# A change to a kernel

A Trainium2 kernel in Tile for eight cores. Each change is traced through the code before it is run; then its result is given, and at the end why.

## The inputs

From the reference program:

~~~python
D_MODEL = 1024
BATCH = 1
SEQ = 1024
DEPTH = 2
GRID_W = 64
CTX_LEN = 256
D_MIX = D_MODEL
D_RET = D_MIX // 2
D_RWKV = D_MIX - D_RET
HEAD_DIM = 64
N_RET_HEADS = D_RET // HEAD_DIM
N_RWKV_HEADS = D_RWKV // HEAD_DIM
RET_CHUNK = 128
LORA_W = 64
LORA_A = 64
SHIFT_K = 3
D_SHIFT = 3 * D_RWKV + LORA_W + LORA_A
D_IN = 4 * D_RET + D_SHIFT + D_RWKV
ROPE_BASE = 10000.0
NORM_EPS = 1e-6
RWKV_GN_EPS = 64e-5
IN_SPLITS = [D_RET, 2 * D_RET, 3 * D_RET, 4 * D_RET, 4 * D_RET + D_SHIFT]
RWKV_SPLITS = [D_RWKV, 2 * D_RWKV, 3 * D_RWKV, 3 * D_RWKV + LORA_W]
kernel_name = 'hymba_retention_rwkv7_prefix_dit'
~~~

The reference program's inputs, by name, type and shape, before any split over the cores:

~~~text
x: bfloat16 [1, 1024, 1024]
c: bfloat16 [1, 1024]
ctx: bfloat16 [1, 256, 1024]
c_ctx: bfloat16 [1024]
norm_w: bfloat16 [2, 1024]
w_mod: bfloat16 [2, 1024, 3072]
b_mod: bfloat16 [2, 3072]
w_in: bfloat16 [2, 1024, 4224]
ret_log_gamma: bfloat16 [2, 2, 8]
ret_norm_w: bfloat16 [2, 512]
rwkv_shift_w: bfloat16 [2, 3, 1664]
rwkv_w0: bfloat16 [2, 2, 512]
rwkv_w2: bfloat16 [2, 2, 64, 512]
rwkv_a0: bfloat16 [2, 2, 512]
rwkv_a2: bfloat16 [2, 2, 64, 512]
rwkv_k_k: bfloat16 [2, 512]
rwkv_k_a: bfloat16 [2, 512]
rwkv_r_k: bfloat16 [2, 8, 64]
rwkv_ln_w: bfloat16 [2, 512]
rwkv_ln_b: bfloat16 [2, 512]
w_out: bfloat16 [2, 1024, 1024]
final_norm_w: bfloat16 [1024]
~~~

## The kernel

This version passes the check below. Parts that the changes do not touch are left out, as marked.

~~~python
import math
import ml_dtypes
import numpy as np
import concourse.bass as bass
from concourse import mybir
from concourse.kernels.custom_comms.mesh import (
    tile_mesh_allgather_device,
    tile_mesh_alltoall_device,
)
from concourse.libnrt import PhysicalAddress
from concourse.replica_groups import get_dma_mask_from_physical, logical_to_physical_core_id
BF = mybir.dt.bfloat16
F32 = mybir.dt.float32
ACT = mybir.ActivationFunctionType
OP = mybir.AluOpType
ALL = ("core_a", "core_b", "hbm")
GROUPS = [list(range(8))]
L = 2
NCH = 20
DECAY = -0.5 * math.exp(-0.5)
def input_shard_spec():
    return {
# ... lines 23 to 38 left out
def _constants():
# ... lines 40 to 59 left out
    def two(f, b=None):
        return np.concatenate([f, f if b is None else b], 0).astype(np.float64)
    cols["mxn"] = -two(lo & b16)
    cols["mxt"] = -two(up & b16)
# ... lines 64 to 75 left out
    for k, v in cols.items():
        off[k] = (p, p + v.shape[1])
        p += v.shape[1]
        parts.append(v)
    cst = np.concatenate(parts, 1).astype(ml_dtypes.bfloat16)
# ... lines 81 to 92 left out
    for k, v in f.items():
        foff[k] = (p, p + v.shape[1])
        p += v.shape[1]
        fparts.append(v)
    fc = np.concatenate(fparts, 1).astype(ml_dtypes.bfloat16)
# ... lines 98 to 104 left out
def kernel(tc, ins, outs):
# ... lines 106 to 115 left out
    ) as pa, tc.psum_pool(name="pb", bufs=2) as pb, tc.psum_pool(name="pz", bufs=2) as pz:
        def A(dt=F32):
            return pa.tile([128, 512 if dt == F32 else 1024], dt, name="A", tag="A")
        def B(dt=F32):
            return pb.tile([128, 512 if dt == F32 else 1024], dt, name="B", tag="B")
        def Zt():
            return pz.tile([128, 512], F32, name="Z", tag="Z")
        mm = nc.tensor.matmul
        V, S, G = nc.vector, nc.scalar, nc.gpsimd
        load = {"a": 0.0, "v": 0.0}
        box = {}
        def cost(e, n):
            load[e] += 60 + 1.04 * n if e == "v" else 80 + 0.83 * n
        def evac(o, i, n=512, e=None):
            if e is None:
                e = "a" if load["a"] <= load["v"] else "v"
            cost(e, n)
            if e == "a":
                return S.copy(o, i)
            return V.tensor_copy(o, i)
        def sync_after(a, b):
            tc.add_manual_dep(a.ins, b.ins.name, mybir.DependencyInfo(mybir.DependencyClass.Sync, mybir.DependencyReason.DATA), reason="order")
        def after(a, b):
            tc.add_manual_dep(a.ins, b.ins.name, mybir.DependencyInfo(mybir.DependencyClass.NoSync, mybir.DependencyReason.DATA), reason="order")
        cst = cp.tile([128, cst_np.shape[1]], BF, name="cst")
        r0t = cp.tile([30, 128], BF, name="r0t")
        rows = cp.tile([36, 128], BF, name="rows")
        crow = cp.tile([16, 128], BF, name="crow")
        wm = cp.tile([128, L, 8, 384], BF, name="wm", tag="wo")
        xs = cp.tile([128, 1024], BF, name="xs", tag="xs")
        cs_ = cp.tile([32, 1024], BF, name="cs_", tag="cs_")
        SD, GD, AD = nc.sync.dma_start, nc.gpsimd.dma_start, nc.scalar.dma_start
# ... lines 148 to 159 left out
        def load_wi(l, js, dep=None):
            if wi[l] is None:
                wi[l] = cp.tile([128, 8, 640], BF, name=f"wi{l}", tag="wi")
# ... lines 163 to 172 left out
        def load_wo(l, dep=None):
            wo[l] = cp.tile([128, 8, 1024], BF, name=f"wo{l}", tag="wo")
            for h in range(2):
                x = SD(out=wo[l][64 * h : 64 * h + 64],
                   in_=ins["w_out"][l, 512 * h : 512 * h + 512, :].rearrange("(r p) n -> p r n", p=64))
                if dep is not None:
                    sync_after(x, dep)
        V.memset(rows[:], 0.0)
        sw = ins["rwkv_shift_w"]
        def both(v, src):
            GD(out=rows[2 * v : 2 * v + 2, :].rearrange("p (d f) -> p d f", d=2),
               in_=src.unsqueeze(1).to_broadcast([2, 2, 64]))
        w2 = cp.tile([65, L, 128], BF, name="w2")
        xb = cp.tile([128, L, 128], BF, name="xb")
        lgb = cp.tile([128, 4], BF, name="lgb")
# ... lines 188 to 206 left out
        def C(k, p0=0, p1=128):
            return cst[p0:p1, CO[k][0] : CO[k][1]]
        ident = C("id")
        def const(v, name):
            t = cp.tile([128, 1], F32, name=name)
            V.memset(t[:], v)
            return t
        eps6 = const(1e-6, "eps6")
        epsm = const(1e-6, "epsm")
        V.memset(epsm[64:128], 64e-5)
        b10 = const(10.0 * math.log(2.0), "b10")
        one1 = cp.tile([128, 128], BF, name="one1")
        V.memset(one1[:], 1.0 / 1024)
        cth = cp.tile([16, 128], F32, name="cth")
        csl = cp.tile([16, 128], BF, name="csl")
        S.activation(cth[:], crow[:], ACT.Tanh, scale=0.5)
        ch_ = cp.tile([16, 128], F32, name="ch_")
        V.tensor_scalar(ch_[:], cth[:], 0.5, 0.5, OP.mult, OP.add)
        V.tensor_tensor(csl[:], ch_[:], crow[:], OP.mult)
        pst = B(BF)
        nc.tensor.transpose(pst[:, 0:16], csl[:], ident[0:16, 0:16])
        cT = cp.tile([128, 16], BF, name="cT")
        V.tensor_copy(cT[:], pst[:, 0:16])
        pst2 = B(BF)
        nc.tensor.transpose(pst2[:, 0:30], r0t[:], ident[0:30, 0:30])
        vec0 = cp.tile([128, 30], F32, name="vec0")
        V.tensor_copy(vec0[:], pst2[:, 0:30])
        md, scl, shb = [None] * L, [None] * L, [None] * L
        def adaln(l):
            mds = cp.tile([128, 3, 2], F32, name=f"mds{l}")
            pm = B()
            for m in range(3):
                for k in range(8):
                    mm(pm[:, 2 * m : 2 * m + 2], lhsT=wm[:, l, k, m * 128 : m * 128 + 128], rhs=cT[:, k::8],
                       start=(k == 0), stop=(k == 7))
            box["mds"] = V.tensor_tensor(mds[:], pm[:, 0:6].rearrange("p (m d) -> p m d", d=2),
                            vec0[:, 3 * l : 3 * l + 3].unsqueeze(2).to_broadcast([128, 3, 2]), OP.add)
            m = cp.tile([128, 8, 6], F32, name=f"md{l}")
            tile_mesh_allgather_device(
                tc, m[:], mds[:].rearrange("p m d -> p (m d)"), "R p f -> S p R f", replica_groups=GROUPS
            )
            md[l] = m[:].rearrange("p r (m d) -> p (r m) d", m=3)
            scl[l] = cp.tile([128, 8, 2], F32, name=f"scl{l}")
            V.scalar_tensor_tensor(scl[l][:], md[l][:, 8:16, :], 1.0,
                                   vec0[:, 6 + 8 * l : 14 + 8 * l].unsqueeze(2).to_broadcast([128, 8, 2]),
                                   OP.add, OP.mult)
            shb[l] = cp.tile([128, 8, 2], BF, name=f"shb{l}")
            V.tensor_copy(shb[l][:], md[l][:, 0:8, :])
        adaln(0)
        xT = cp.tile([128, 8, 160], F32, name="xT")
        hsC = cp.tile([128, 8, 32], BF, name="hsC")
        hsA = cp.tile([128, 8, 64], BF, name="hsA")
        hsB = cp.tile([128, 8, 64], BF, name="hsB")
        hC = cp.tile([128, 8, 8, 32], BF, name="hC")
        hA = cp.tile([128, 8, 8, 64], BF, name="hA")
        hB = cp.tile([128, 8, 8, 64], BF, name="hB")
        rsx = cp.tile([128, 160], F32, name="rsx")
        b3 = cp.tile([128, 2], F32, name="b3")
        hx = cp.tile([128, 160], BF, name="hx")
        W = 1283
        xP = wp.tile([128, W], BF, name="xP")
        def new_u():
            box["u"] = wp.tile([128, 8, 160], F32, name="u", tag="KR")
            box["sqx"] = wp.tile([128, 8, 160], BF, name="sqx", tag="qk")
        new_u()
        for h in range(4):
            p = A(BF)
            for k in range(2):
                kt = 2 * h + k
                nc.tensor.transpose(p[:, k * 160 : k * 160 + 32], cs_[:, kt * 128 : kt * 128 + 128], ident[0:32, 0:32])
                nc.tensor.transpose(p[:, k * 160 + 32 : k * 160 + 160], xs[:, kt * 128 : kt * 128 + 128], ident)
            pv = p[:, 0:320].rearrange("p (a b) -> p a b", a=2)
            V.tensor_copy(xT[:, 2 * h : 2 * h + 2, :], pv)
            S.activation(box["sqx"][:, 2 * h : 2 * h + 2, :], xT[:, 2 * h : 2 * h + 2, :], ACT.Square)
        def lnexp():
            return S.preload_act_table_set("natural_log_exp_and_others")
        def warm(n, rhs):
            p = Zt()
            for _ in range(n):
                mm(p[:], lhsT=one1[:], rhs=rhs, start=True, stop=True)
        def norm_x(t0):
            p = B()
            for k in range(8):
                mm(p[:, t0:160], lhsT=one1[:], rhs=box["sqx"][:, k, t0:160], start=(k == 0), stop=(k == 7))
            S.activation(rsx[:, t0:160], p[:, t0:160], ACT.Ln, bias=eps6[:])
            S.activation(rsx[:, t0:160], rsx[:, t0:160], ACT.Exp, scale=-0.5)
        def gathers(*triples):
            with tc.collective(replica_groups=GROUPS, shared_outs=[o for o, _, _ in triples], sems=len(triples)) as cc:
                incs = [cc.remote_dma_broadcast_einops(o, i, remote_sem=sem, repeat=pat)
                        for (o, i, pat), sem in zip(triples, cc.sems)]
                for (o, _, _), inc, sem in zip(triples, incs, cc.sems):
                    cc.wait_inc(sem, inc, acquire=[o])
        def scale_u(l, j):
            S.mul(box["u"][:, j, 32:160], xT[:, j, 32:160], scl[l][:, j, 0:1])
            G.tensor_scalar(box["u"][:, j, 0:32], xT[:, j, 0:32], scl[l][:, j, 1:2], None, OP.mult)
        def norm_h(l):
            norm_x(0)
            if l == 0:
                x = V.tensor_tensor(box["u"][:], xT[:], rsx[:].unsqueeze(1).to_broadcast([128, 8, 160]), OP.mult)
                after(x, box["mds"])
            def mul(dst, a, b):
                if l == 0:
                    d = 1 if a == 0 else 0
                    return V.tensor_tensor(dst[:], box["u"][:, :, a:b], scl[l][:, :, d : d + 1].to_broadcast([128, 8, b - a]), OP.mult)
                return V.tensor_tensor(dst[:], box["u"][:, :, a:b], rsx[:, a:b].unsqueeze(1).to_broadcast([128, 8, b - a]), OP.mult)
            warm(6, box["sqx"][:].rearrange("p a b -> p (a b)")[:, 0:512])
            mul(hsC, 0, 32)
            mul(hsA, 32, 96)
            x = mul(hsB, 96, 160)
            p, pb3 = B(), A()
            for src, c0, n in ((hsC, 0, 32), (hsA, 32, 64), (hsB, 96, 64)):
                for k in range(8):
                    mm(p[:, c0 : c0 + n], lhsT=wi[l][:, k, 384:512], rhs=src[:, k, :], start=(k == 0), stop=(k == 7))
            for k in range(8):
                mm(pb3[:, 0:2], lhsT=wi[l][:, k, 384:512], rhs=shb[l][:, k, :], start=(k == 0), stop=(k == 7))
            V.tensor_copy(b3[:], pb3[:, 0:2])
            V.tensor_scalar(hx[:, 0:32], p[:, 0:32], b3[:, 1:2], None, OP.add)
            V.tensor_scalar(hx[:, 32:160], p[:, 32:160], b3[:, 0:1], None, OP.add)
            gathers(
                (hC[:], hsC[:], "R p k f -> S p R k f"),
                (xP[:, 1:257].rearrange("p (r f) -> p r f", r=8), hx[:, 0:32], "R p f -> S p R f"),
                (xP[:, 258:1282].rearrange("p (r f) -> p r f", r=8), hx[:, 32:160], "R p f -> S p R f"),
                (hA[:], hsA[:], "R p k f -> S p R k f"),
                (hB[:], hsB[:], "R p k f -> S p R k f"),
            )
            warm(10, hsB[:].rearrange("p k f -> p (k f)"))
            return x
        pl0 = lnexp()
        last_h = norm_h(0)
        first_h = last_h
        late = []
        fc = cp.tile([128, fc_np.shape[1]], BF, name="fc")
        late.append(SD(out=fc[:], in_=d_fc[:]))
        rope = cp.tile([128, 2, 1024], BF, name="rope")
        late.append(SD(out=rope[:], in_=d_rope[:]))
        late.append(SD(out=wm[:, 1], in_=ins["w_mod"][1, :, :].rearrange("(k p) n -> p k n", p=128)))
        def FC(k, p0=0, p1=128):
            return fc[p0:p1, FO[k][0] : FO[k][1]]
        dummy = cp.tile([128, 1], BF, name="dummy")
        gate_op = G.tensor_copy(dummy[:], hsB[:, 7, 63:64])
        rkP = wp.tile([128, W], BF, name="rkP")
        vP = wp.tile([128, W], BF, name="vP")
        addT = wp.tile([128, 1280], BF, name="addT")
        gate = wp.tile([128, 1280], BF, name="gate")
        txw = wp.tile([65, 1280], BF, name="txw")
        XTE = wp.tile([128, NCH, 80], BF, name="XTE")
        X2F = wp.tile([128, NCH, 80], BF, name="X2F")
        O1 = wp.tile([128, NCH, 64], BF, name="O1")
        O2 = wp.tile([128, NCH, 64], BF, name="O2")
        Y1 = wp.tile([128, NCH, 64], BF, name="Y1")
        ZN = wp.tile([128, NCH, 64], BF, name="ZN")
        mixT = wp.tile([128, 8, 160], BF, name="mixT")
        got = wp.tile([128, 8, 160], BF, name="got")
# ... lines 360 to 362 left out
        pst = B(BF)
        nc.tensor.transpose(pst[:, 0:36], rows[:], ident[0:36, 0:36])
        vec = cp.tile([128, 36], F32, name="vec")
        with tc.issue_after(last_h.ins):
            V.tensor_copy(vec[:], pst[:, 0:36])
        lg = cp.tile([128, 4], F32, name="lg")
        lgd = cp.tile([128, 2], F32, name="lgd")
        T = []
        def tables(l):
            t = {}
            def mk(name, shape, dt=BF):
                t[name] = cp.tile(shape, dt, name=f"{name}_{l}")
                return t[name]
            def v(i):
                return vec[:, 2 * i + l : 2 * i + l + 1]
            def vs(b, i):
                return vec[:, b + 3 * l + i : b + 3 * l + i + 1]
            drk, dx, dv = mk("drk", [128, 3, 128]), mk("dx", [128, 3, 128]), mk("dv", [128, 3, 128])
            hv = mk("hv", [128, 4], F32)
            X = V if l == 0 else G
# ... lines 383 to 408 left out
        def ret_tables(l):
            t = T[l]
            def mk(name, shape, dt=BF):
                t[name] = cp.tile(shape, dt, name=f"{name}_{l}")
                return t[name]
            lf, lb = lg[:, 2 * l : 2 * l + 1], lg[:, 2 * l + 1 : 2 * l + 2]
            dm, d2 = mk("dm", [128, 128]), cp.tile([128, 2, 128], F32, name="d2", tag="d2")
# ... lines 416 to 431 left out
        def flat(name):
            tag = free.pop(0)
            o = wp.tile([128, 1280], BF, name=name, tag=tag)
            held[name] = tag
            return o
        def mat(name):
            tag = free.pop(0)
            held[name] = tag
            return wp.tile([128, NCH, 64], BF, name=name, tag=tag)
        def drop(*names):
            for n in names:
                free.append(held.pop(n))
        SEGS = [(0, 256), (256, 512), (768, 512)]
        CG = [(0, 4), (4, 8), (12, 8)]
        def bc(k, n, w=64):
            return C(k).unsqueeze(1).to_broadcast([128, n, w])
        def chv(x):
            return x[:].rearrange("p (c t) -> p c t", t=64)
        def layer(l):
            t = T[l]
            last = l == L - 1
            def vv(i):
                return vec[:, 2 * i + l : 2 * i + l + 1]
            bia = wp.tile([128, 5, 2], F32, name="bia")
            def bias(j):
                p = B()
                for k in range(8):
                    mm(p[:, 0:2], lhsT=wi[l][:, k, j * 128 : j * 128 + 128], rhs=shb[l][:, k, :], start=(k == 0), stop=(k == 7))
                V.tensor_copy(bia[:, j], p[:, 0:2])
            def steps(j, fin, which=(0, 1, 2)):
                for i in which:
                    h, n = ((hC, 256), (hA, 512), (hB, 512))[i]
                    p = B()
                    for k in range(8):
# ... lines 466 to 469 left out
                        if k == 7:
                            fin(i, p[:, 0:n].rearrange("p (r f) -> p r f", r=8), n,
                                bia[:, j, (1 if i == 0 else 0) : (2 if i == 0 else 1)])
                        yield
            def gemm(j, fin, which=(0, 1, 2)):
                for _ in steps(j, fin, which):
                    pass
            queue = []
            def fill(n, pin=None):
                box["pin"] = pin
                for _ in range(n):
                    while queue:
                        try:
                            next(queue[0])
                            break
                        except StopIteration:
                            queue.pop(0)
                box["pin"] = None
            def view(tile, i, c0, l0):
                if i == 0:
                    return tile[:, c0 : c0 + 256].rearrange("p (r f) -> p r f", r=8)
                return tile[:, l0 : l0 + 1024].rearrange("p (r f) -> p r f", r=8)[:, :, 64 * (i - 1) : 64 * i]
            def to_buf(dst, c0, l0, engs):
                def fin(i, p, n, b):
                    cost(engs[i], n)
                    if engs[i] == "v":
                        box["ev"] = V.tensor_scalar(view(dst, i, c0, l0), p, b, None, OP.add)
                    else:
                        box["ev"] = S.activation(view(dst, i, c0, l0), p, ACT.Identity, bias=b)
                return fin
            def convs(seg, *args):
                tok0, n = seg
                b = tok0 + (1 if tok0 < 256 else 2)
                for tap in range(3):
                    for ps, p0, lhs, c0, src, r0, rev in args:
                        w = src[r0 : r0 + 64, b + tap - 1 : b + tap - 1 + n].rearrange("p (c t) -> p c t", t=64)
                        if rev:
                            w = w[:, :, ::-1]
                        mm(ps[p0 : p0 + 64, 0:n], lhsT=lhs[r0 : r0 + 64, tap, c0 : c0 + 64], rhs=w,
                           start=(tap == 0), stop=(tap == 2))
            def prod(Lf, Rf, fin, n=64, add=None, f=()):
                groups = CG if n <= 64 else [(5 * i, 5) for i in range(4)] if n <= 100 else [(4 * i, 4) for i in range(5)]
                for gi, (c0, per) in enumerate(groups):
                    p = A()
                    if add is not None:
                        mm(p[:, 0 : per * n], lhsT=ident, rhs=add(c0, per), start=True, stop=False)
                    for i in range(per):
                        for d in range(2):
                            q = slice(64 * d, 64 * d + 64)
                            o = p[q, i * n : i * n + n]
                            rr = Rf(c0 + i, d, q)
                            if len(rr.shape) == 3:
                                o = o.rearrange("p (a b) -> p a b", a=rr.shape[1])
                            x = mm(o, lhsT=Lf(c0 + i, d, q), rhs=rr, start=add is None, stop=add is None or i == per - 1)
                    fin(c0, per, p[:, 0 : per * n].rearrange("p (c t) -> p c t", t=n))
                    box["lastp"] = x
                    fill(f[gi] if gi < len(f) else 0, x)
            def M(x):
                return lambda c, d, q: x[q, c]
            def into(o, e=None):
                return lambda c0, n, p: evac(o[:, c0 : c0 + n], p, 64 * n, e)
            def P(o, Lm, Rm, e=None):
                prod(M(Lm), M(Rm), into(o, e))
                return o
            def mask(o, k, sl=None):
                def fin(c0, n, p):
                    cost("v", 64 * n)
                    V.tensor_tensor(o[:, c0 : c0 + n], p, bc(k, n), OP.mult)
                return fin
            tanhs = []
            e1x = wp.tile([128, NCH, 65], BF, name="e1x", tag="e1x")
            V.memset(e1x[:, :, 0:1], 1.0)
            tha = flat("tha")
            for sg in SEGS:
                a, n = sg
                p, pa2 = A(), A()
                convs(sg, (p, 0, t["dx"], 0, xP, 0, False), (pa2, 0, t["dx"], 0, xP, 64, False),
                      (pa2, 64, t["dx"], 64, xP, 64, True))
                tanhs.append(S.activation(txw[0:64, a : a + n], p[0:64, 0:n], ACT.Tanh))
                tanhs.append(S.activation(tha[:, a : a + n], pa2[:, 0:n], ACT.Tanh, scale=0.5, bias=t["hv"][:, 2:3]))
            lw = flat("lw")[:].rearrange("p (a b) -> p a b", b=128)
            for a, n in SEGS:
                p = A()
                for i in range(n // 128):
                    mm(p[:, i * 128 : i * 128 + 128], lhsT=txw[:, a + i * 128 : a + i * 128 + 128], rhs=w2[:, l], start=True, stop=True)
                thz = wp.tile([128, 512], F32, name="thz", tag="f", bufs=3)
                tanhs.append(S.activation(thz[:, 0:n], p[:, 0:n], ACT.Tanh, scale=0.5))
# ... lines 557 to 562 left out
            if l == 0:
                for x in late:
                    sync_after(x, box["ev"])
            else:
                load_wo(l, dep=box["ev"])
            ei = flat("ei")
            pc_ = wp.tile([128, NCH], F32, name="pcd")
            for a, n in SEGS:
                p = A()
                for i in range(n // 128):
                    c = a // 128 + i
                    mm(p[0:64, i * 128 : i * 128 + 128], lhsT=lw[:, c, 0:64], rhs=C("tif"), start=True, stop=True)
                    mm(p[64:128, i * 128 : i * 128 + 128], lhsT=lw[:, c, 64:128], rhs=C("tib"), start=True, stop=True)
                pv = p[:, 0:n].rearrange("p (c t) -> p c t", t=64)
                cs = slice(a // 64, (a + n) // 64)
# ... lines 578 to 583 left out
            for sg in SEGS:
                a, n = sg
                pk, pr = A(), A()
                convs(sg, (pk, 0, t["drk"], 0, rkP, 64, False), (pr, 64, t["drk"], 64, rkP, 0, True),
                      (pk, 64, t["drk"], 64, rkP, 64, True), (pr, 0, t["drk"], 0, rkP, 0, False))
                V.tensor_copy(k2[:, a : a + n], pk[:, 0:n])
                S.activation(sq[:, a : a + n], pk[:, 0:n], ACT.Square, scale=vv(1))
                evac(r2[:, a : a + n], pr[:, 0:n], n, "v" if a == 256 else "a")
            pl_ = lnexp()
            for x in tanhs:
                after(pl_, x)
            with tc.issue_after(pl_.ins):
                rn = flat("rn")
                for a, n in SEGS:
                    p = A()
                    mm(p[:, 0:n], lhsT=C("ob"), rhs=sq[:, a : a + n], start=True, stop=True)
                    lnt = wp.tile([128, 512], F32, name="lnt", tag="f", bufs=3)
                    S.activation(lnt[:, 0:n], p[:, 0:n], ACT.Ln, scale=float(2.0**20))
# ... lines 602 to 604 left out
            qk = wp.tile([128, 1280], BF, name="qk", tag="qk")
            gh = wp.tile([128, 1280], BF, name="gh")
            def fin_gate(i, p, n, b):
                c0, w = (0, 256) if i == 0 else (256 + 512 * (i - 1), 512)
                box["gl"] = S.activation(view(gh, i, 0, 256), p, ACT.Identity, bias=b)
            gmul = []
            def silu(lo, hi):
                n = hi - lo
                gm = wp.tile([128, 512], BF, name="gm", tag="gm", bufs=3)
                e = wp.tile([128, 512], F32, name="ge", tag="f", bufs=3)
                V.tensor_scalar(gm[:, 0:n], gh[:, lo:hi], -80.0, None, OP.max)
                S.activation(e[:, 0:n], gm[:, 0:n], ACT.Exp, scale=-1.0)
                S.activation(e[:, 0:n], e[:, 0:n], ACT.Ln, bias=1.0)
                S.activation(gm[:, 0:n], e[:, 0:n], ACT.Exp, scale=-1.0)
                gmul.append((lo, hi, gm))
            gemm(0, to_buf(qk, 0, 256, "aaa"))
            bias(4)
            gemm(4, to_buf(vP, 1, 258, "aaa"), (0,))
            if not last:
                gemm(1, fin_gate, (0,))
            queue.append(steps(4, to_buf(vP, 1, 258, "aaa"), (1, 2)))
# ... lines 626 to 633 left out
            KR = wp.tile([128, NCH, 2, 64], BF, name="KR", tag="KR")
# ... lines 635 to 656 left out
            def kr0(c, d, q):
                return KR[q, c, 0]
            def kr(c, d, q):
                return KR[q, c].rearrange("p a b -> p (a b)")
            load["a"] = load["v"] = 0.0
            XN, Ar = mat("XN"), mat("Ar")
            BT, HT = mat("BT"), mat("HT")
            XT = XTE[:, :, 0:64]
            BG = wp.tile([128, NCH, 2, 64], BF, name="BG")
            BH, GT = BG[:, :, 0, :], BG[:, :, 1, :]
            def fin_two(o1, m1, o2, m2):
                def fin(c0, n, p):
                    cost("v", 64 * n)
                    V.tensor_tensor(o1[:, c0 : c0 + n], p[:, :, 0:64], bc(m1, n), OP.mult)
                    evac(o2[:, c0 : c0 + n], p[:, :, 64:128], 64 * n, "a")
                    G.tensor_tensor(o2[:, c0 : c0 + n], o2[:, c0 : c0 + n], bc(m2, n), OP.mult)
                return fin
            def fin_a(c0, n, p):
                cost("v", 64 * n)
                V.tensor_tensor(XN[:, c0 : c0 + n], p, bc("mxn", n), OP.mult)
                evac(Ar[:, c0 : c0 + n], p, 64 * n, "a")
            def small(o):
                return lambda c0, n, p: evac(o[:, c0 : c0 + n], p, 16 * n, "v")
            prod(kr0, M(bt), fin_a)
            prod(M(bt), kr, fin_two(XT, "mxt", GT, "mi"), n=128)
            S1 = wp.tile([128, NCH, 16], BF, name="S1")
            S2 = wp.tile([128, NCH, 16], BF, name="S2")
            S3 = wp.tile([128, NCH, 16], BF, name="S3")
            X2T, F1 = X2F[:, :, 0:64], X2F[:, :, 64:80]
            def fin_x2(c0, n, p):
                cost("v", 16 * n)
                evac(X2T[:, c0 : c0 + n], p[:, :, 0:64], 64 * n)
                V.tensor_tensor(F1[:, c0 : c0 + n], p[:, :, 64:80], bc("e16", n, 16), OP.add)
# ... lines 690 to 698 left out
            KB = wp.tile([128, NCH, 128], BF, name="KB")
            def toks(src, dst):
                for c0, n in CG:
                    p = A()
                    for i in range(n):
                        for d in range(2):
                            q = slice(64 * d, 64 * d + 64)
                            mm(p[q, i * 64 : i * 64 + 64], lhsT=src(c0 + i, d, q), rhs=ident[q, q], start=True, stop=True)
                    evac(dst[:, c0 : c0 + n], p[:, 0 : 64 * n].rearrange("p (a b) -> p a b", b=64), 64 * n)
            t1 = flat("t1")[:, 0:1024]
            t2 = flat("t2")[:, 0:1024]
            G.tensor_tensor(t1, qk[:, 256:1280], rope[:, 0], OP.mult)
            for h in range(2):
                p = A()
                hs = slice(512 * h, 512 * h + 512)
                mm(p[:], lhsT=C("rot"), rhs=qk[:, 256 + 512 * h : 768 + 512 * h], start=True, stop=True)
                evac(t2[:, hs], p[:], 512, "a")
                G.tensor_tensor(t2[:, hs], t2[:, hs], rope[:, 1, hs], OP.mult)
# ... lines 717 to 730 left out
            def fin_t16(c0, n, p):
                cost("v", 64 * n)
                V.tensor_tensor(T16T[:, c0 : c0 + n].rearrange("p c (b j) -> p c b j", b=4),
                                p.unsqueeze(2).to_broadcast([128, n, 4, 16]),
                                C("m16").rearrange("p (b j) -> p b j", b=4).unsqueeze(1).to_broadcast([128, n, 4, 16]), OP.mult)
# ... lines 736 to 739 left out
            vPr = wp.tile([64, W], BF, name="vPr", tag="vPr")
            V.tensor_copy(vPr[:, 641:1283], vP[64:128, 0:642][:, ::-1])
            S.copy(vPr[:, 0:641], vP[64:128, 642:1283][:, ::-1])
            for c0, n in CG:
                p = A()
                for i in range(n):
                    b = (c0 + i) * 64 + (1 if c0 < 4 else 2)
                    for tap in range(3):
                        mm(p[0:64, i * 64 : i * 64 + 64], lhsT=vP[64:128, b + tap - 1 : b + tap + 63],
                           rhs=t["dv"][64:128, tap, 0:64], start=(tap == 0), stop=(tap == 2))
                        s0 = W - 1 - (b + 62 + tap)
                        mm(p[64:128, i * 64 : i * 64 + 64], lhsT=vPr[0:64, s0 : s0 + 64],
                           rhs=t["dv"][0:64, tap, 0:64], start=(tap == 0), stop=(tap == 2))
                evac(V2[:, c0 : c0 + n].rearrange("p a b -> p (a b)"), p[:, 0 : 64 * n], 64 * n)
            toks(kr0, KB[:, :, 0:64])
            def odd(x):
                return lambda c, d, q: x[q, c].rearrange("p (b w j) -> p b w j", b=2, w=2)[:, :, 1, :]
            def odds(o):
                def fin(c0, n, p):
                    evac(o[:, c0 : c0 + n].rearrange("p c (b w j) -> p c b w j", b=2, w=2)[:, :, :, 1, :],
                         p.rearrange("p c (b j) -> p c b j", b=2), 32 * n)
                return fin
            prod(M(O1), odd(T16T), odds(Y1), n=32, f=(1, 2, 2))
            prod(M(BT), M(V2), lambda c0, n, p: evac(KB[:, c0 : c0 + n, 64:128], p, 64 * n))
            with tc.issue_after(box["lastp"].ins):
                kdt = flat("kdt")[:].rearrange("p (d a b) -> p d a b", d=2, a=10)
                vt = wp.tile([128, 10, 64], BF, name="vt")
                p = A(BF)
                for c in range(10):
                    nc.tensor.transpose(p[:, c * 64 : c * 64 + 64], kr_[:, c * 128 : c * 128 + 128], ident[0:64, 0:64])
                for d in range(2):
                    if d:
                        V.tensor_scalar(kdt[:, d].rearrange("p a b -> p (a b)"), p[:, 0:640], t["kd"][:, d : d + 1], None, OP.mult)
                    else:
                        S.mul(kdt[:, d].rearrange("p a b -> p (a b)"), p[:, 0:640], t["kd"][:, d : d + 1])
                p = A(BF)
                for c in range(10):
                    b0 = c * 128 + (1 if c < 2 else 2)
                    nc.tensor.transpose(p[:, c * 64 : c * 64 + 64], vP[0:64, b0 : b0 + 128], ident[0:64, 0:64])
                evac(vt[:].rearrange("p a b -> p (a b)"), p[:, 0:640], 640, "v")
            prod(M(T16N), odd(Y1), odds(T16T), n=32,
                 add=lambda c0, n: T16T[:, c0 : c0 + n].rearrange("p c (b w j) -> p c b w j", b=2, w=2)[:, :, :, 1, :], f=(1, 2, 2))
            with tc.issue_after(box["lastp"].ins):
                rord = [list(range(10)), [1, 0] + list(range(9, 1, -1))]
                Ss = wp.tile([128, 10, 64], F32, name="Ss", tag="e1x")
                V.memset(Ss[:, 0], 0.0)
                for s0, ns in ((0, 8), (8, 1)):
                    pu = A()
                    for s in range(ns):
                        for d in range(2):
                            c = rord[d][s0 + s]
                            mm(pu[64 * d : 64 * d + 64, s * 64 : s * 64 + 64], lhsT=kdt[:, d, c], rhs=vt[:, c], start=True, stop=True)
                    for s in range(ns):
                        V.scalar_tensor_tensor(Ss[:, s0 + s + 1], Ss[:, s0 + s], t["cd"][:], pu[:, s * 64 : s * 64 + 64], OP.mult, OP.add)
                Sn = wp.tile([128, 10, 64], BF, name="Sn")
                G.tensor_copy(Sn[0:64], Ss[0:64])
# ... lines 796 to 799 left out
            Y2 = wp.tile([128, NCH, 32], BF, name="Y2")
# ... lines 801 to 803 left out
            fill(100)
            if l == 0:
                load_wi(1, [3, 2, 1, 4, 0])
            with tc.issue_after(box["lastp"].ins):
                sc = flat("sc")[:].rearrange("p (a b) -> p a b", b=128)
                for a, n in SEGS:
                    p = A()
                    cs = slice(a // 128, (a + n) // 128)
                    for i in range(n // 128):
                        c = a // 128 + i
                        mm(p[:, i * 128 : i * 128 + 128], lhsT=kr_[:, c * 128 : c * 128 + 128], rhs=qr[:, c * 128 : c * 128 + 128],
                           start=True, stop=True)
                    V.tensor_tensor(sc[:, cs], p[:, 0:n].rearrange("p (c t) -> p c t", t=128),
                                    t["dm"][:].unsqueeze(1).to_broadcast([128, n // 128, 128]), OP.mult)
                Qd = flat("Qd")[:].rearrange("p (a b) -> p a b", b=128)
                q3 = qr.rearrange("p (c t) -> p c t", t=128)
                G.tensor_tensor(Qd[0:64], q3, t["qd"][:, 0].unsqueeze(1).to_broadcast([64, 10, 128]), OP.mult)
                x = V.tensor_tensor(Qd[64:128], q3, t["qd"][:, 1].unsqueeze(1).to_broadcast([64, 10, 128]), OP.mult)
                drop("qr", "kr", "kdt")
            sync_after(x, box["lastp"])
            KH = mat("KH")
            prod(M(bt), M(dg), into(BH))
            prod(M(kt), M(dg), into(KH))
            if not last:
                silu(0, 256)
            silu(256, 768)
            silu(768, 1280)
            WU = wp.tile([128, NCH, 128], BF, name="WU")
            flip = [0]
            def fin_wu(c0, n, p):
                flip[0] ^= 1
                cost("v" if flip[0] else "a", 512)
                if flip[0]:
                    V.tensor_scalar(WU[:, c0 : c0 + n], p, -1.0, None, OP.mult)
                else:
                    S.mul(WU[:, c0 : c0 + n], p, -1.0)
            prod(M(T16T), M(KB), fin_wu, n=128)
            def wk(c, d, q):
                return WU[q, c, 0:64]
            MT, QT = mat("MT"), mat("QT")
            for c0, per in [(4 * i, 4) for i in range(5)]:
                p = A()
                pv = p[:].rearrange("p (c a t) -> p c a t", a=2, t=64)
                cs = slice(c0, c0 + per)
                for i in range(per):
                    for d in range(2):
                        q = slice(64 * d, 64 * d + 64)
                        mm(p[q, i * 128 : i * 128 + 128], lhsT=wk(c0 + i, d, q),
                           rhs=BG[q, c0 + i].rearrange("p a b -> p (a b)"), start=(i == 0), stop=False)
                mm(pv[:, :, 0, :], lhsT=ident, rhs=dg[:, cs], start=False, stop=True)
                evac(MT[:, cs], pv[:, :, 0, :], 256, "a")
                V.tensor_tensor(QT[:, cs], pv[:, :, 1, :], KR[:, cs, 1, :], OP.add)
            drop("BT", "T16T", "T16N", "kt", "bt", "dg")
            for lo, hi, gm in gmul:
                G.tensor_tensor(gate[:, lo:hi], gh[:, lo:hi], gm[:, 0 : hi - lo], OP.mult)
            order = [list(range(NCH)), [3, 2, 1, 0] + list(range(19, 3, -1))]
            Zh = wp.tile([128, NCH, 64], BF, name="Zh", tag="vPr")
            V.memset(Zh[:, 0], 0.0)
            for s in range(NCH - 1):
                o = Zt()
                for d in range(2):
                    c = order[d][s]
                    q = slice(64 * d, 64 * d + 64)
                    mm(o[q, 0:64], lhsT=KH[q, c], rhs=V2[q, c], start=True, stop=False)
                for d in range(2):
                    c = order[d][s]
                    q = slice(64 * d, 64 * d + 64)
                    mm(o[q, 0:64], lhsT=BH[q, c], rhs=WU[q, c, 64:128], start=False, stop=False)
                for d in range(2):
                    c = order[d][s]
                    q = slice(64 * d, 64 * d + 64)
                    mm(o[q, 0:64], lhsT=MT[q, c], rhs=Zh[q, s], start=False, stop=True)
                S.copy(Zh[:, s + 1], o[:, 0:64])
                for X, s0, s1 in ((G, 0, 4), (G, 4, 10), (G, 10, 16), (V, 16, 20)):
                    if s + 1 == s1 - 1:
                        c0 = 0 if s0 == 0 else 24 - s1
                        X.tensor_copy(ZN[0:64, s0:s1], Zh[0:64, s0:s1])
                        X.tensor_copy(ZN[64:128, c0 : c0 + s1 - s0], Zh[64:128, s0:s1][:, ::-1])
            drop("MT", "KH")
            if l == 0:
                adaln(1)
                load_wo(0)
            vT = flat("vT")
            for sg in SEGS:
                a, n = sg
                p = A()
                for c in range(n // 128):
                    convs((a + 128 * c, 128), (p[:, 128 * c : 128 * c + 128], 64, t["dv"], 64, vP, 64, False))
                V.tensor_copy(vT[64:128, a : a + n], p[64:128, 0:n])
            for a, n in SEGS:
                p = A()
                mm(p[64:128, 0:n], lhsT=t["rkl"][0:64], rhs=rk[0:64, a : a + n], start=True, stop=True)
                V.tensor_tensor(addT[64:128, a : a + n], p[64:128, 0:n], vT[64:128, a : a + n], OP.mult)
                V.tensor_scalar(addT[64:128, a : a + n], addT[64:128, a : a + n], t["hv"][64:128, 1:2], None, OP.add)
            drop("rk", "vT")
            def groups(x, sl):
                return x[:].rearrange("p (g f) -> p g f", f=256)[:, sl]
            for pc3 in ([0], [2, 3], [1, 4]):
                if last and pc3 == [0]:
                    continue
                ng = len(pc3)
                n = 256 * ng
                p = A()
                for gi, gg in enumerate(pc3):
                    for i in range(2):
                        c = 2 * gg + i
                        o = p[0:64, gi * 256 + i * 128 : gi * 256 + i * 128 + 128]
                        mm(o, lhsT=vt[:, c], rhs=sc[:, c], start=True, stop=False)
                        mm(o, lhsT=Sn[:, c], rhs=Qd[:, c], start=False, stop=True)
                    for i in range(4):
                        c = 4 * gg + i
                        o = p[64:128, gi * 256 + i * 64 : gi * 256 + i * 64 + 64]
                        mm(o, lhsT=V2[:, c], rhs=HT[:, c], start=True, stop=False)
                        mm(o, lhsT=WU[:, c, 64:128], rhs=GT[:, c], start=False, stop=False)
                        mm(o, lhsT=ZN[:, c], rhs=QT[:, c], start=False, stop=True)
                sl = slice(pc3[0], pc3[-1] + 1, (pc3[1] - pc3[0]) if ng > 1 else 1)
                ysq = wp.tile([128, 512], BF, name="ysq", tag="ysq", bufs=2)
                S.activation(ysq[:, 0:n], p[:, 0:n], ACT.Square)
                box["ysq"] = ysq
                pn = B()
                mm(pn[:, 0:n], lhsT=C("on"), rhs=ysq[:, 0:n], start=True, stop=True)
                rs = wp.tile([128, 512], F32, name="rs", tag="f", bufs=3)
                S.activation(rs[:, 0:n], pn[:, 0:n], ACT.Ln, bias=epsm[:])
                S.activation(rs[:, 0:n], rs[:, 0:n], ACT.Exp, scale=-0.5)
                yb = wp.tile([128, 512], BF, name="yb", tag="yb", bufs=2)
                yv = yb[:, 0:n].rearrange("p (g f) -> p g f", f=256)
                V.scalar_tensor_tensor(yb[:, 0:n], p[:, 0:n], t["hv"][:, 0:1], rs[:, 0:n], OP.mult, OP.mult)
                V.tensor_tensor(yv, yv, groups(addT, sl), OP.add)
                if pc3 == [0]:
                    V.tensor_tensor(mixT[:, :, 0:32], yb[:, 0:n].rearrange("p (r f) -> p r f", f=32),
                                    gate[:, 0:256].rearrange("p (r f) -> p r f", f=32), OP.mult)
                else:
                    sl2 = slice(sl.start - 1, sl.stop - 1, sl.step)
                    V.tensor_tensor(mixT[:, :, 32:160].rearrange("p (g r) f -> p g r f", r=2)[:, sl2],
                                    yb[:, 0:n].rearrange("p (g r f) -> p g r f", r=2, f=128),
                                    gate[:, 256:1280].rearrange("p (g r f) -> p g r f", r=2, f=128)[:, sl2], OP.mult)
            drop("Qd", "sc", "V2", "HT", "QT")
            warm(10, box["ysq"][:])
            new_u()
            tile_mesh_alltoall_device(tc, got[:], mixT[:], replica_groups=GROUPS)
            t0 = 32 if last else 0
            if last:
                fin = cp.tile([128, 8, 128], BF, name="fin", tag="xs")
                box["pf"] = [A(BF), A(BF)]
            for j in range(8):
                p = B()
                for r in range(8):
                    mm(p[:, t0:160], lhsT=wo[l][:, r, j * 128 : j * 128 + 128], rhs=got[:, r, t0:160], start=(r == 0), stop=(r == 7))
                if not last:
                    V.scalar_tensor_tensor(xT[:, j, 0:32], p[:, 0:32], md[l][:, 16 + j, 1:2], xT[:, j, 0:32], OP.mult, OP.add)
                V.scalar_tensor_tensor(xT[:, j, 32:160], p[:, 32:160], md[l][:, 16 + j, 0:1], xT[:, j, 32:160], OP.mult, OP.add)
                S.activation(box["sqx"][:, j, t0:160], xT[:, j, t0:160], ACT.Square)
                if not last:
                    scale_u(l + 1, j)
                else:
                    G.tensor_scalar(fin[:, j], xT[:, j, 32:160], vec0[:, 22 + j : 23 + j], None, OP.mult)
                    nc.tensor.transpose(box["pf"][j // 4][:, (j % 4) * 128 : (j % 4) * 128 + 128], fin[:, j], ident)
            if not last:
                norm_h(l + 1)
        for l in range(L):
            layer(l)
        p = A()
        for k in range(8):
            mm(p[:, 0:1], lhsT=box["sqx"][:, k, 32:160], rhs=one1[:, 0:1], start=(k == 0), stop=(k == 7))
        rst = cp.tile([128, 1], F32, name="rst")
        S.activation(rst[:], p[:, 0:1], ACT.Ln, bias=eps6[:])
        S.activation(rst[:], rst[:], ACT.Exp, scale=-0.5)
        ot = cp.tile([128, 1024], BF, name="ot", tag="cs_")
        for h in range(2):
            hs = slice(256 * h, 256 * h + 256)
            S.mul(ot[:, 256 * h : 256 * h + 256], box["pf"][0][:, hs], rst[:])
            V.tensor_scalar(ot[:, 512 + 256 * h : 768 + 256 * h], box["pf"][1][:, hs], rst[:], None, OP.mult)
        land = [x[:].rearrange("p a b c -> p (a b c)").rearrange("p (r f) -> p r f", f=1024) for x in (hA, hB)]
        quarters = [slice(256 * q, 256 * q + 256) for q in (0, 2, 1, 3)]
        with tc.collective(replica_groups=GROUPS, shared_outs=[hA[:], hB[:]], sems=4, alternate_barrier_sems=True) as cc:
            for arm in tc.SwitchCoreId([mybir.EngineType.Pool]):
                rank = arm.logical % 8
                node = arm.node_id_4
                def phys(r):
                    return PhysicalAddress.from_phys(
                        int(logical_to_physical_core_id(arm.logical - rank + r, node)) % 128, node_id=node)
                def mask(r):
                    return get_dma_mask_from_physical(phys(r).phys, phys(0).phys)
                if rank:
                    for sem, q in zip(cc.sems, quarters):
                        cc.remote_dma(land[rank // 4][:, rank % 4, q], ot[:, q], remote_sem=sem, pid=phys(0).pnc,
                                      routing_id=phys(0).rid, dma_engine_mask=mask(rank))
                else:
                    cc.wait_entry_barrier(synchronizes=[hA[:], hB[:]])
                    for sem, q in zip(cc.sems, quarters):
                        cc.wait_inc(sem, sum(bin(mask(r)).count("1") for r in range(1, 8)),
                                    acquire=[x[:, r, q] for x in land for r in range(4)])
        SD(out=out[0, 0:128, :], in_=ot[:])
        for q in quarters:
            AD(out=out[0, 128:512, q].rearrange("(r p) f -> p r f", p=128), in_=land[0][:, 1:4, q])
            SD(out=out[0, 512:1024, q].rearrange("(r p) f -> p r f", p=128), in_=land[1][:, :, q])
~~~

## The check

Each version is built for the chip and then run in the instruction-level simulator with its race detector on. The run must end, and the outputs must be finite and agree with the reference within bounds. A version can fail by a data race, a semaphore race, a deadlock, NaN or inf, wrong values, a read of memory that it has not written, or a refusal by the build. The simulator fills memory that was never written with NaN and refuses most reads of bytes that still belong to an earlier tile. Tile gives a tile its slot at its first write; tiles of one tag take their slots in the order in which the code first writes them, while other ready work may be reordered; a deadlock over slots is found when the kernel is built.

## Change 1, to the kernel above

~~~diff
--- before.py
+++ after.py
@@ -283,7 +283,7 @@
         def warm(n, rhs):
             p = Zt()
             for _ in range(n):
-                mm(p[:], lhsT=one1[:], rhs=rhs, start=True, stop=True)
+                mm(p[:, 0 : rhs.shape[1]], lhsT=one1[:], rhs=rhs, start=True, stop=True)
         def norm_x(t0):
             p = B()
             for k in range(8):
@@ -874,7 +874,7 @@
                     q = slice(64 * d, 64 * d + 64)
                     mm(o[q, 0:64], lhsT=MT[q, c], rhs=Zh[q, s], start=False, stop=True)
                 S.copy(Zh[:, s + 1], o[:, 0:64])
-                for X, s0, s1 in ((G, 0, 4), (G, 4, 10), (G, 10, 16), (V, 16, 20)):
+                for X, s0, s1 in ((G, 0, 4), (G, 4, 10), (V, 10, 16), (V, 16, 20)):
                     if s + 1 == s1 - 1:
                         c0 = 0 if s0 == 0 else 24 - s1
                         X.tensor_copy(ZN[0:64, s0:s1], Zh[0:64, s0:s1])
@@ -898,7 +898,7 @@
             drop("rk", "vT")
             def groups(x, sl):
                 return x[:].rearrange("p (g f) -> p g f", f=256)[:, sl]
-            for pc3 in ([0], [2, 3], [1, 4]):
+            for pc3 in ([0], [2, 3], [1], [4]):
                 if last and pc3 == [0]:
                     continue
                 ng = len(pc3)
@@ -938,15 +938,20 @@
                                     yb[:, 0:n].rearrange("p (g r f) -> p g r f", r=2, f=128),
                                     gate[:, 256:1280].rearrange("p (g r f) -> p g r f", r=2, f=128)[:, sl2], OP.mult)
             drop("Qd", "sc", "V2", "HT", "QT")
-            warm(10, box["ysq"][:])
+            warm(18, box["ysq"][:, 0:256])
+            warm(6, mixT[:, 4:8].rearrange("p a b -> p (a b)")[:, 0:512])
             new_u()
             tile_mesh_alltoall_device(tc, got[:], mixT[:], replica_groups=GROUPS)
             t0 = 32 if last else 0
             if last:
                 fin = cp.tile([128, 8, 128], BF, name="fin", tag="xs")
                 box["pf"] = [A(BF), A(BF)]
+                def fin_t(j):
+                    nc.tensor.transpose(box["pf"][j // 4][:, (j % 4) * 128 : (j % 4) * 128 + 128], fin[:, j], ident)
             for j in range(8):
                 p = B()
+                if last and j > 1:
+                    fin_t(j - 2)
                 for r in range(8):
                     mm(p[:, t0:160], lhsT=wo[l][:, r, j * 128 : j * 128 + 128], rhs=got[:, r, t0:160], start=(r == 0), stop=(r == 7))
                 if not last:
@@ -956,15 +961,18 @@
                 if not last:
                     scale_u(l + 1, j)
                 else:
-                    G.tensor_scalar(fin[:, j], xT[:, j, 32:160], vec0[:, 22 + j : 23 + j], None, OP.mult)
-                    nc.tensor.transpose(box["pf"][j // 4][:, (j % 4) * 128 : (j % 4) * 128 + 128], fin[:, j], ident)
+                    V.tensor_scalar(fin[:, j], xT[:, j, 32:160], vec0[:, 22 + j : 23 + j], None, OP.mult)
             if not last:
                 norm_h(l + 1)
+            else:
+                fin_t(6)
+                box["pn"] = A()
+                for k in range(8):
+                    mm(box["pn"][:, 0:1], lhsT=box["sqx"][:, k, 32:160], rhs=one1[:, 0:1], start=(k == 0), stop=(k == 7))
+                fin_t(7)
         for l in range(L):
             layer(l)
-        p = A()
-        for k in range(8):
-            mm(p[:, 0:1], lhsT=box["sqx"][:, k, 32:160], rhs=one1[:, 0:1], start=(k == 0), stop=(k == 7))
+        p = box["pn"]
         rst = cp.tile([128, 1], F32, name="rst")
         S.activation(rst[:], p[:, 0:1], ACT.Ln, bias=eps6[:])
         S.activation(rst[:], rst[:], ACT.Exp, scale=-0.5)
~~~

### Trace

1. Hunks in order.
 - (a) `warm` writes `p[:, 0 : rhs.shape[1]]` of a tag-`Z` bank instead of all 512 columns.
 - (b) The `ZN` copy for slots 10..16 moves from `G` to `V`.
 - (c) The group list goes from `[0],[2,3],[1,4]` to `[0],[2,3],[1],[4]`. This adds one tile each of tags `A`, `B`, `ysq`, `f` and `yb` per layer.
 - (d) `warm(10, ysq)` becomes `warm(18, ysq[:, 0:256])` plus `warm(6, ...)` on `mixT`, both on tag `Z`.
 - (e) `fin_t` is defined; transposes into `box["pf"]` trail by two trips.
 - (f) The write of `fin[:, j]` moves from `G` to `V`.
 - (g) The final sum of squares moves into `layer` as `box["pn"]`, a tag-`A` tile between `fin_t(6)` and `fin_t(7)`; `p = box["pn"]` follows the layers.

2. Hunk (a), shapes. The printed callers pass 2-D views. In `norm_h` the `sqx` view is 8·160 = 1280 columns cut to 512, and `hsB` is 8·64 = 512. For these the output stays `p[:, 0:512]`, 2 KiB, one bank. `.shape` of an access pattern is already used in `rr.shape[1]`. The new widths are 256 and 512, equal on output and moving operand. Callers in left-out lines cannot be checked.

3. Hunk (b), coverage. The test `s + 1 == s1 - 1` fires at s+1 = 3, 9, 15, 19. For (10, 16), c0 = 24 − 16 = 8. The lower half writes `ZN[0:64, 10:16]` and the upper half `ZN[64:128, 8:14]`. Upper ranges over the four entries are 0:4, 14:20, 8:14 and 4:8, so all 20 are written. The source `Zh[..., 10:16]` is written at s+1 = 10..15 by `S.copy(Zh[:, s + 1], ...)`; slot 15 comes just before the copy in the same trip. Tile orders the V read after that S write. Later S writes touch slots 16..19 only.

4. Is the copy legal on V? It is a bf16 SBUF copy with one input and a reversed middle axis, the form V already runs for (16, 20). Input and output both start at partition 0 or 64, and there is no second SBUF tensor input, so the copy cannot be the first instruction of the two-input quadrant hang in the Trainium skill's VectorE page.

5. Hunk (c), group [1]. ng = 1, n = 256, `sl = slice(1, 2, 1)`; the conditional never reads `pc3[1]`. Chunks: c = 2, 3 in the retention half and 4..7 in the other, filling p columns 0..255 in both halves. `groups(addT, sl)` is [128, 1, 256], matching `yv`. `sl2 = slice(0, 1, 1)`; the `mixT` view is [128, 4, 2, 128] cut to [128, 1, 2, 128], and `yb` rearranged is [128, 1, 2, 128], as is `gate`. Group [4]: `sl = slice(4, 5, 1)`, `sl2 = slice(3, 4, 1)`, chunks 8, 9 and 16..19. Group [2,3] gives sl2 = 1:3. Pairs 0..3 are therefore each written once, with the column mapping of the old [1,4] step.

6. Accumulation in those groups. Each output slice opens with `start=True` and closes with `stop=True` before the next slice of the same partition half opens. The Trainium skill's PSUM page states that a first matmul clears the bits of its bank on the quadrants it writes. Here only finished slices lose bits, and their data stay. The halves 0:64 and 64:128 lie in different quadrants.

7. Do the extra tiles deadlock? `ysq` and `yb` have two buffers, `f` three. In each trip `ysq` feeds Square then the matmul, `rs` feeds the scale, and `yb` feeds the `mixT` product; none waits on a later group. Only the last `ysq` is kept, for `warm`, and no later `ysq` is needed before that read. First writes follow code order. No cycle forms.

8. Hunk (d), is `ysq` written where it is read? The last group is now [4] with n = 256, and `S.activation(ysq[:, 0:n], ...)` writes 0:256. The old 512-wide read would have met unwritten bytes; `box["ysq"][:, 0:256]` closes this.

9. Is `mixT[:, 4:8]`, 640 contiguous columns cut to 512, fully written? Columns 32:160 are written in every layer by step 5. Columns 0:32 come from the `pc3 == [0]` branch, skipped when `last`. `mixT` is allocated once, outside `layer`, so in layer 1 they hold layer 0's values: finite and of this tile. The result goes to a `Z` tile that nobody reads. The all-to-all also only reads `mixT`, so read meets read; layer 1's later writes are held by Tile's tracking. The stationary `one1` is 128×128 bf16, matching.

10. Hunk (e), does every transpose follow its `fin` write? Trips j = 2..7 issue `fin_t(0)`..`fin_t(5)`, then `fin_t(6)` and `fin_t(7)` follow the loop. `fin[:, j-2]` was written two trips earlier. Eight 128-column blocks of the two `pf` tiles, four in each, are filled. The `fin` that `fin_t` captures is the tile: every other `fin` in `layer` is a parameter or sits in an inner function.

11. Do the delayed first writes upset tag `A`? First writes run `pf[0]` at j = 2, `pf[1]` at j = 6, then `pn`, the order of the `A()` calls. `pf` is read only with `rst`, and `rst` needs `pn`, so three slots are held together. The earlier tail needed the same three, since its `p = A()` also came before any `pf` read. The pool's buffer count is left out, but the demand does not rise. In the loop, `p = B()` rotates two banks with both updates of `xT` reading each; `fin_t(j-2)` waits on an earlier V write.

12. Hunk (f). V takes `xT` fp32 with a `[128, 1]` fp32 scalar `vec0[:, 22+j]`, index at most 29 of 30, and writes bf16 SBUF. The preceding V instruction writes `xT[:, j, 32:160]`. The Trainium skill warns that a same-engine read after write on VectorE needs a semaphore; this is a tile dependency through `xT`, which Tile generates. No tile is hidden from it.

13. Hunk (g). `pn` reads `sqx[:, k, 32:160]`; with t0 = 32 each j writes exactly that range by Square before the block. `box["sqx"]` is still the tile from `new_u()` in layer 1. The transposes around the group go to `pf` banks, not to `pn`'s, so the eight-step accumulation in column 0 is untouched. `box["pn"]` is set because l = 1 is last, then read as `p[:, 0:1]`.

14. Weighing. No fault was found on any schedule. The riskiest new accesses are the wide read of `mixT` in the last layer, closed by the single allocation and layer 0's write of columns 0:32, and the narrowed `ysq` read, closed by the 0:256 slice. Slot demand in tag `A` matches the earlier tail. The forecast is that the version passes.

Verdict before the run: it passes the check (chance of passing: 92 in 100).

### Result

The version passed the check.

## Why change 1 passed

A near version read memory that it had not written, or went out of bounds:

~~~text
concourse.bass_interp.WorkerFailure: Worker process crashed during simulation: 1 (exit code 1), 5 (exit code 1), 6 (exit code 1)
Worker 1 raised RuntimeError: Attempt to read data for sbuf tensor ysq_2562 (id: 158) accessed memory that's potentially conflicting with
- ysq_2506 (line 920, id: 152)
(The other workers' errors are in this exception's `raised`, and on stderr.)
~~~

From that version to this one:

~~~diff
--- before.py
+++ after.py
@@ -284,5 +284,5 @@
             p = Zt()
             for _ in range(n):
-                mm(p[:], lhsT=one1[:], rhs=rhs, start=True, stop=True)
+                mm(p[:, 0 : rhs.shape[1]], lhsT=one1[:], rhs=rhs, start=True, stop=True)
         def norm_x(t0):
             p = B()
@@ -939,5 +939,5 @@
                                     gate[:, 256:1280].rearrange("p (g r f) -> p g r f", r=2, f=128)[:, sl2], OP.mult)
             drop("Qd", "sc", "V2", "HT", "QT")
-            warm(10, box["ysq"][:])
+            warm(18, box["ysq"][:, 0:256])
             warm(6, mixT[:, 4:8].rearrange("p a b -> p (a b)")[:, 0:512])
             new_u()
~~~

The change could most easily have broken at the `warm` call that reads `box["ysq"]`. With `for pc3 in ([0], [2, 3], [1], [4]):` the last group has n = 256, so `S.activation(ysq[:, 0:n], p[:, 0:n], ACT.Square)` fills only columns 0:256 of that tile. Before the change the last group was `[1, 4]`, n = 512, and that full write protected `warm(10, box["ysq"][:])`.

The near version kept the 512-column read. Its message reports a read of `ysq_2562` that conflicts with `ysq_2506`. With `bufs=2`, the tile of `[4]` takes the slot that the tile of `[2, 3]` had filled to 512 columns; those are likely the two tiles named. Columns 256:512 thus still belonged to the earlier tile. The rule, that such a read is refused, comes from the stated check and the message.

Here `warm(18, box["ysq"][:, 0:256])` reads only what was written, and `mm(p[:, 0 : rhs.shape[1]], ...)` narrows the output to match.

The other wide read, of `mixT[:, 4:8]`, is safe in the last layer, where `[0]` is skipped: `mixT` is made once outside `layer`, and layer 0 wrote its columns 0:32. The simulator's pass does not settle the chip; there it is not run.

The trace in hindsight. The forecast was right. Step 8 decided it: n = 256 for `[4]`, closed by the 0:256 slice. The near version's message confirms that step's hazard and shows that the leftover columns were held by an earlier `ysq` tile.

Step 11 is false in a detail: "both updates of `xT` reading each". In the last layer, the one with `fin_t`, the update of `xT[:, j, 0:32]` stands under `if not last`, so one update reads each bank. Its slot argument is unaffected. Step 7 is false in a detail too: `ysq` does not feed Square; `p` does, and Square writes `ysq`, which the matmul then reads. Its conclusion stands. The other counts hold on recount: `ZN` ranges 0:4, 14:20, 8:14 and 4:8, 640 columns of `mixT`, three tag-`A` tiles held together.

The `A` pool's buffer count is left out; step 11 rested on unchanged demand, and the pass settles that the build found no deadlock.

To carry over. When a loop's last group is made smaller, check every read after the loop that takes the last tile at full width: it must read only columns that were written in that tile, here by cutting it to the columns that the last trip writes, with the matmul output cut to the same width.
